# MoE expert loop: the combine matmuls are deferred by one more member, with a fixed lead of up-projection chunks replacing the per-layer split table

A Trainium2 kernel in Tile, reviewed for correctness before it was run.

## The reference

~~~python
import jax, jax.numpy as jnp
from jax import lax
import numpy as np
D_MODEL = 1024
BATCH = 1
SEQ = 256
DEPTH = 2
HEAD_DIM = 64
D_MIX = D_MODEL
RET_HEADS = 4
GMLP_GROUPS = 4
NSA_HEADS = 8
NSA_KV_HEADS = 2
NSA_GROUP = NSA_HEADS // NSA_KV_HEADS
RET_WIDTH = RET_HEADS * HEAD_DIM
GMLP_WIDTH = GMLP_GROUPS * HEAD_DIM
NSA_WIDTH = NSA_HEADS * HEAD_DIM
KV_WIDTH = NSA_KV_HEADS * HEAD_DIM
N_BRANCH = 3
RET_CHUNK = 128
GMLP_CHUNK = 128
CMP_LEN = 32
CMP_STRIDE = 16
CMP_HIDDEN = 128
SEL_BLOCK = 64
SEL_TOPK = 8
WINDOW = 512
NSA_Q_BLOCK = 64
ROPE_THETA = 10000.0
N_EXPERTS = 16
N_EXPERT_GROUPS = 4
EXPERTS_PER_GROUP = N_EXPERTS // N_EXPERT_GROUPS
EXPERT_TOPK = 2
D_EXPERT = 512
NORM_EPS = 1e-6
NEG_INF = -1e30
FORCE_SCORE = 1e4
IN_SPLITS = (RET_WIDTH, RET_WIDTH, RET_WIDTH, RET_WIDTH, GMLP_WIDTH, GMLP_WIDTH, NSA_WIDTH,
             KV_WIDTH, KV_WIDTH, KV_WIDTH, KV_WIDTH, KV_WIDTH, KV_WIDTH, NSA_HEADS * N_BRANCH)
N_IN = sum(IN_SPLITS)
kernel_name = "hybrid_retention_gmlp_nsa_grouped_moe"
def rms_norm(x, g):
    xf = x.astype(jnp.float32)
    y = xf * lax.rsqrt(jnp.mean(xf * xf, axis=-1, keepdims=True) + NORM_EPS)
    return (y * g.astype(jnp.float32)).astype(x.dtype)
def layer_norm(x, g):
    xf = x.astype(jnp.float32)
    mu = jnp.mean(xf, axis=-1, keepdims=True)
    var = jnp.mean(jnp.square(xf - mu), axis=-1, keepdims=True)
    return ((xf - mu) * lax.rsqrt(var + NORM_EPS) * g.astype(jnp.float32)).astype(x.dtype)
def rope(x, pos):
    half = x.shape[-1] // 2
    inv_freq = jnp.power(ROPE_THETA, -jnp.arange(half, dtype=jnp.float32) / half)
    ang = pos.astype(jnp.float32)[..., None] * inv_freq
    cos = jnp.cos(ang)[:, :, None, :]
    sin = jnp.sin(ang)[:, :, None, :]
    xf = x.astype(jnp.float32)
    x1, x2 = xf[..., :half], xf[..., half:]
    return jnp.concatenate([x1 * cos - x2 * sin, x1 * sin + x2 * cos], axis=-1).astype(x.dtype)
def retention(q, k, v, g, pos, norm_g):
    B, S, H, d = q.shape
    C = RET_CHUNK
    nC = S // C
    dt = q.dtype
    q = rope(q, pos)
    k = rope(k, pos) * (d ** -0.5)
    log_gamma = jnp.log1p(-jnp.power(2.0, -5.0 - jnp.arange(H, dtype=jnp.float32)))
    idx = jnp.arange(C, dtype=jnp.float32)
    diff = idx[:, None] - idx[None, :]
    decay_in = jnp.where(diff >= 0, jnp.exp(jnp.maximum(diff, 0.0)[None] * log_gamma[:, None, None]), 0.0).astype(dt)
    decay_q = jnp.exp((idx + 1.0)[:, None] * log_gamma[None]).astype(dt)
    decay_k = jnp.exp((C - 1.0 - idx)[:, None] * log_gamma[None]).astype(dt)
    decay_chunk = jnp.exp(C * log_gamma).astype(dt)
    qc = q.reshape(B, nC, C, H, d).swapaxes(0, 1)
    kc = k.reshape(B, nC, C, H, d).swapaxes(0, 1)
    vc = v.reshape(B, nC, C, H, d).swapaxes(0, 1)
    def step(state, qkv):
        qb, kb, vb = qkv
        inner = jnp.einsum('bnhd,bmhd->bhnm', qb, kb) * decay_in
        o = jnp.einsum('bhnm,bmhe->bnhe', inner, vb)
        o = o + jnp.einsum('bnhd,bhde->bnhe', qb, state) * decay_q[None, :, :, None]
        state = state * decay_chunk[None, :, None, None] + jnp.einsum('bmhd,bmhe->bhde', kb * decay_k[None, :, :, None], vb)
        return state, o
    state0 = jnp.zeros((B, H, d, d), dt)
    _, o = lax.scan(step, state0, (qc, kc, vc))
    o = rms_norm(o.swapaxes(0, 1).reshape(B, S, H, d), norm_g)
    return o.reshape(B, S, H * d) * jax.nn.silu(g)
def chunked_spatial_gating(u, v, ln_g, w_s, b_s):
    B, S, _ = u.shape
    nC = S // GMLP_CHUNK
    u = jax.nn.gelu(u)
    v = layer_norm(jax.nn.gelu(v), ln_g)
    vc = v.reshape(B, nC, GMLP_CHUNK, GMLP_GROUPS, HEAD_DIM)
    causal = jnp.tril(jnp.ones((GMLP_CHUNK, GMLP_CHUNK), dtype=bool))
    w = jnp.where(causal[None], w_s, 0.0)
    s = jnp.einsum('gts,bnsgc->bntgc', w, vc) + b_s.T[None, None, :, :, None]
    return u * s.reshape(B, S, GMLP_WIDTH)
def compress_blocks(kv, pe, w1, w2):
    B, S, G, d = kv.shape
    chunks = kv.reshape(B, S // CMP_STRIDE, CMP_STRIDE, G, d)
    blocks = jnp.concatenate([chunks[:, :-1], chunks[:, 1:]], axis=2)
    h = jax.nn.gelu(jnp.einsum('bnlgd,ldh->bngh', blocks + pe[None, None, :, None, :], w1))
    return jnp.einsum('bngh,hd->bngd', h, w2)
def masked_softmax(s, mask):
    p = jax.nn.softmax(jnp.where(mask, s.astype(jnp.float32), NEG_INF), axis=-1)
    return p * mask
def native_sparse_attention(q, kc_raw, vc_raw, ks, vs, kw, vw, gate_logits, pos,
                            q_norm_g, k_norm_g, pe_k, pe_v, w1_k, w2_k, w1_v, w2_v):
    B, S, H, d = q.shape
    G, R = NSA_KV_HEADS, NSA_GROUP
    dt = q.dtype
    scale = d ** -0.5
    q = rope(rms_norm(q, q_norm_g), pos)
    kc = compress_blocks(kc_raw, pe_k, w1_k, w2_k)
    vc = compress_blocks(vc_raw, pe_v, w1_v, w2_v)
    kc = rope(rms_norm(kc, k_norm_g[0]), pos[:, CMP_LEN - 1::CMP_STRIDE])
    ks = rope(rms_norm(ks, k_norm_g[1]), pos)
    kw = rope(rms_norm(kw, k_norm_g[2]), pos)
    n_cmp = kc.shape[1]
    n_sel = S // SEL_BLOCK
    top_n = min(SEL_TOPK, n_sel)
    cmp_start = jnp.arange(n_cmp) * CMP_STRIDE
    cmp_end = cmp_start + CMP_LEN - 1
    sel_start = jnp.arange(n_sel) * SEL_BLOCK
    overlap = ((cmp_start[:, None] < sel_start[None] + SEL_BLOCK) & (cmp_start[:, None] + CMP_LEN > sel_start[None])).astype(jnp.float32)
    ks_blk = ks.reshape(B, n_sel, SEL_BLOCK, G, d).transpose(0, 3, 1, 2, 4)
    vs_blk = vs.reshape(B, n_sel, SEL_BLOCK, G, d).transpose(0, 3, 1, 2, 4)
    kw_pad = jnp.pad(kw, ((0, 0), (WINDOW, 0), (0, 0), (0, 0)))
    vw_pad = jnp.pad(vw, ((0, 0), (WINDOW, 0), (0, 0), (0, 0)))
    gates = jax.nn.sigmoid(gate_logits.reshape(B, S, G, R, N_BRANCH))
    n_blk = S // NSA_Q_BLOCK
    q_blocks = q.reshape(B, n_blk, NSA_Q_BLOCK, G, R, d).swapaxes(0, 1)
    g_blocks = gates.reshape(B, n_blk, NSA_Q_BLOCK, G, R, N_BRANCH).swapaxes(0, 1)
    b_ix = jnp.arange(B)[:, None, None, None]
    g_ix = jnp.arange(G)[None, :, None, None]
    sel_off = jnp.arange(SEL_BLOCK)
    win_off = jnp.arange(NSA_Q_BLOCK + WINDOW) - WINDOW
    j = jnp.arange(n_sel)
    def block(args):
        i, qb, gb = args
        t = i * NSA_Q_BLOCK + jnp.arange(NSA_Q_BLOCK)
        s_c = jnp.einsum('bqgrd,bngd->bgrqn', qb, kc) * scale
        p_c = masked_softmax(s_c, cmp_end[None, :] <= t[:, None])
        o_c = jnp.einsum('bgrqn,bngd->bqgrd', p_c.astype(dt), vc)
        imp = jnp.einsum('bgrqn,nj->bgqj', p_c, overlap)
        cur = t // SEL_BLOCK
        forced = (j[None] == 0) | (j[None] == cur[:, None]) | (j[None] == cur[:, None] - 1)
        allowed = sel_start[None] <= t[:, None]
        score = jnp.where(forced, FORCE_SCORE, jnp.where(allowed, imp, -1.0))
        _, idx = lax.top_k(score, top_n)
        k_g = ks_blk[b_ix, g_ix, idx]
        v_g = vs_blk[b_ix, g_ix, idx]
        tok = idx[..., None] * SEL_BLOCK + sel_off
        m_s = (tok <= t[None, None, :, None, None]).reshape(B, G, 1, NSA_Q_BLOCK, top_n * SEL_BLOCK)
        s_s = jnp.einsum('bqgrd,bgqkld->bgrqkl', qb, k_g).reshape(B, G, R, NSA_Q_BLOCK, top_n * SEL_BLOCK) * scale
        p_s = masked_softmax(s_s, m_s).reshape(B, G, R, NSA_Q_BLOCK, top_n, SEL_BLOCK)
        o_s = jnp.einsum('bgrqkl,bgqkld->bqgrd', p_s.astype(dt), v_g)
        start = i * NSA_Q_BLOCK
        k_w = lax.dynamic_slice_in_dim(kw_pad, start, NSA_Q_BLOCK + WINDOW, axis=1)
        v_w = lax.dynamic_slice_in_dim(vw_pad, start, NSA_Q_BLOCK + WINDOW, axis=1)
        spos = start + win_off
        m_w = (spos[None] <= t[:, None]) & (t[:, None] - spos[None] < WINDOW) & (spos[None] >= 0)
        s_w = jnp.einsum('bqgrd,bsgd->bgrqs', qb, k_w) * scale
        p_w = masked_softmax(s_w, m_w)
        o_w = jnp.einsum('bgrqs,bsgd->bqgrd', p_w.astype(dt), v_w)
        return gb[..., 0:1] * o_c + gb[..., 1:2] * o_s + gb[..., 2:3] * o_w
    out = lax.map(block, (jnp.arange(n_blk), q_blocks, g_blocks))
    return out.swapaxes(0, 1).reshape(B, S, H * d)
def grouped_moe(h, router_w, router_b, w_gate, w_up, w_down):
    B, S, D = h.shape
    probs = jax.nn.softmax((h @ router_w).astype(jnp.float32), axis=-1)
    sel = (probs + router_b.astype(jnp.float32)).reshape(B, S, N_EXPERT_GROUPS, EXPERTS_PER_GROUP)
    group_score = jnp.sum(lax.top_k(sel, EXPERT_TOPK)[0], axis=-1)
    best_group = jnp.argmax(group_score, axis=-1)
    in_group = (best_group[..., None] == jnp.arange(N_EXPERT_GROUPS))[..., None]
    sel = jnp.where(in_group, sel, NEG_INF).reshape(B, S, N_EXPERTS)
    _, top_idx = lax.top_k(sel, EXPERT_TOPK)
    top_w = jnp.take_along_axis(probs, top_idx, axis=-1)
    top_w = top_w / jnp.sum(top_w, axis=-1, keepdims=True)
    gates = jnp.einsum('bske,bsk->bse', jax.nn.one_hot(top_idx, N_EXPERTS, dtype=jnp.float32), top_w).astype(h.dtype)
    out = jnp.zeros_like(h)
    for e in range(N_EXPERTS):
        a = jax.nn.silu(h @ w_gate[e]) * (h @ w_up[e])
        out = out + (gates[..., e:e + 1] * a) @ w_down[e]
    return out
def setup_inputs(seed: int = 0) -> dict:
    key = jax.random.key(seed)
    ks = jax.random.split(key, 32)
    f32 = jnp.float32
    nrm = lambda k, shape, s: jax.random.normal(k, shape, f32) * s
    L = DEPTH
    return {
        "x": nrm(ks[0], (BATCH, SEQ, D_MODEL), 1.0),
        "c": nrm(ks[1], (BATCH, D_MODEL), 1.0),
        "positions": (jnp.arange(SEQ, dtype=jnp.int32)[None, :] + jax.random.randint(ks[2], (BATCH, 1), 0, 1024, dtype=jnp.int32)),
        "ada_w": nrm(ks[3], (L, D_MODEL, 6 * D_MODEL), 0.5 * D_MODEL ** -0.5),
        "ada_b": nrm(ks[4], (L, 6 * D_MODEL), 0.02),
        "norm_mix_g": 1.0 + nrm(ks[5], (L, D_MODEL), 0.05),
        "norm_ffn_g": 1.0 + nrm(ks[6], (L, D_MODEL), 0.05),
        "w_in": nrm(ks[7], (L, D_MODEL, N_IN), D_MODEL ** -0.5),
        "w_out": nrm(ks[8], (L, D_MIX, D_MODEL), D_MIX ** -0.5),
        "ret_norm_g": 1.0 + nrm(ks[9], (L, RET_HEADS, HEAD_DIM), 0.05),
        "gmlp_ln_g": 1.0 + nrm(ks[10], (L, GMLP_WIDTH), 0.05),
        "gmlp_ws": nrm(ks[11], (L, GMLP_GROUPS, GMLP_CHUNK, GMLP_CHUNK), GMLP_CHUNK ** -0.5),
        "gmlp_b": 1.0 + nrm(ks[12], (L, GMLP_GROUPS, GMLP_CHUNK), 0.05),
        "nsa_q_norm_g": 1.0 + nrm(ks[13], (L, HEAD_DIM), 0.05),
        "nsa_k_norm_g": 1.0 + nrm(ks[14], (L, N_BRANCH, HEAD_DIM), 0.05),
        "cmp_pe_k": nrm(ks[15], (L, CMP_LEN, HEAD_DIM), 0.1),
        "cmp_pe_v": nrm(ks[16], (L, CMP_LEN, HEAD_DIM), 0.1),
        "cmp_w1_k": nrm(ks[17], (L, CMP_LEN, HEAD_DIM, CMP_HIDDEN), (CMP_LEN * HEAD_DIM) ** -0.5),
        "cmp_w2_k": nrm(ks[18], (L, CMP_HIDDEN, HEAD_DIM), CMP_HIDDEN ** -0.5),
        "cmp_w1_v": nrm(ks[19], (L, CMP_LEN, HEAD_DIM, CMP_HIDDEN), (CMP_LEN * HEAD_DIM) ** -0.5),
        "cmp_w2_v": nrm(ks[20], (L, CMP_HIDDEN, HEAD_DIM), CMP_HIDDEN ** -0.5),
        "router_w": nrm(ks[21], (D_MODEL, N_EXPERTS), D_MODEL ** -0.5),
        "router_b": nrm(ks[22], (N_EXPERTS,), 0.01),
        "moe_w_gate": nrm(ks[23], (L, N_EXPERTS, D_MODEL, D_EXPERT), D_MODEL ** -0.5),
        "moe_w_up": nrm(ks[24], (L, N_EXPERTS, D_MODEL, D_EXPERT), D_MODEL ** -0.5),
        "moe_w_down": nrm(ks[25], (L, N_EXPERTS, D_EXPERT, D_MODEL), D_EXPERT ** -0.5),
    }
def reference(x, c, positions, ada_w, ada_b, norm_mix_g, norm_ffn_g, w_in, w_out,
              ret_norm_g, gmlp_ln_g, gmlp_ws, gmlp_b, nsa_q_norm_g, nsa_k_norm_g,
              cmp_pe_k, cmp_pe_v, cmp_w1_k, cmp_w2_k, cmp_w1_v, cmp_w2_v,
              router_w, router_b, moe_w_gate, moe_w_up, moe_w_down):
    B, S, _ = x.shape
    offsets = [int(o) for o in np.cumsum(IN_SPLITS)[:-1]]
    for l in range(DEPTH):
        mod = jax.nn.silu(c) @ ada_w[l] + ada_b[l]
        sh1, sc1, g1, sh2, sc2, g2 = [m[:, None, :] for m in jnp.split(mod, 6, axis=-1)]
        h = rms_norm(x, norm_mix_g[l]) * (1.0 + sc1) + sh1
        z = h @ w_in[l]
        rq, rk, rv, rg, gu, gv, nq, kc, vc, kse, vse, kwi, vwi, gl = jnp.split(z, offsets, axis=-1)
        head = lambda a, n: a.reshape(B, S, n, HEAD_DIM)
        y_ret = retention(head(rq, RET_HEADS), head(rk, RET_HEADS), head(rv, RET_HEADS), rg, positions, ret_norm_g[l])
        y_gmlp = chunked_spatial_gating(gu, gv, gmlp_ln_g[l], gmlp_ws[l], gmlp_b[l])
        y_nsa = native_sparse_attention(
            head(nq, NSA_HEADS), head(kc, NSA_KV_HEADS), head(vc, NSA_KV_HEADS),
            head(kse, NSA_KV_HEADS), head(vse, NSA_KV_HEADS), head(kwi, NSA_KV_HEADS), head(vwi, NSA_KV_HEADS),
            gl, positions, nsa_q_norm_g[l], nsa_k_norm_g[l],
            cmp_pe_k[l], cmp_pe_v[l], cmp_w1_k[l], cmp_w2_k[l], cmp_w1_v[l], cmp_w2_v[l])
        y = jnp.concatenate([y_ret, y_gmlp, y_nsa], axis=-1) @ w_out[l]
        x = x + g1 * y
        h2 = rms_norm(x, norm_ffn_g[l]) * (1.0 + sc2) + sh2
        x = x + g2 * grouped_moe(h2, router_w, router_b, moe_w_gate[l], moe_w_up[l], moe_w_down[l])
    return x
_drawn_inputs = setup_inputs
def setup_inputs(seed=0):
    import zlib
    import numpy as np
    out = dict(_drawn_inputs(seed))
    spreads = {}
    factors = {'gmlp_ln_g': 2.721,
     'nsa_q_norm_g': 3.568,
     'nsa_k_norm_g': 8.0,
     'cmp_pe_k': 3.745,
     'ret_norm_g': 3.321,
     'cmp_pe_v': 2.71,
     'gmlp_b': 3.292}
    for name, (base, spread) in spreads.items():
        noise = np.random.default_rng([zlib.crc32(name.encode()), seed]).standard_normal(out[name].shape)
        drawn = base * np.exp(spread * noise) if base else spread * noise
        out[name] = __import__('jax').numpy.asarray(drawn.astype(out[name].dtype))
    for name, factor in factors.items():
        out[name] = (out[name] * factor).astype(out[name].dtype)
    return out
~~~

## The kernel before

This version passed the check below.

Parts that the change does not touch are left out, as marked.

~~~python
import contextlib
import numpy as np
import concourse.bass as bass
import concourse.tile as tile
from concourse import mybir
from concourse.masks import make_identity
F32 = mybir.dt.float32
F32R = mybir.dt.float32r
BF16 = mybir.dt.bfloat16
I32 = mybir.dt.int32
AF = mybir.ActivationFunctionType
OP = mybir.AluOpType
AX = mybir.AxisListType
PSUM = bass.MemoryType.PSUM
L = 2
S = 256
NE = 16
CAP = 64
RING = 11
RES = 13
ND = 4
CAB = (((0, 2, 15), (0, 0, 16)), ((2, 4, 4), (0, 2, 8), (2, 4, 15), (0, 0, 16)))
SW = 32
NST = 4
ST0 = 4
HOT = 4
NBIG = 10
CAPS = [CAP] * HOT + [CAP + SW] + [CAP] * (NBIG - HOT - 1) + [SW] * (NE - NBIG)
XGR = (((0, 0, CAP), (1, 64, CAP), (2, 128, CAP), (3, 192, CAP)),
       ((10, 128, SW), (4, 0, CAP), ("x", 192, SW), (11, 160, SW), (5, 64, CAP)),
       ((12, 128, SW), (6, 0, CAP), (13, 160, SW), (7, 64, CAP)),
       ((14, 128, SW), (8, 0, CAP), (9, 64, CAP), (15, 160, SW)))
TB = 1
PEV = ((3,), ())
LK = 2
F1 = True
F2 = False
ENG3 = (mybir.EngineType.PE, mybir.EngineType.Activation, mybir.EngineType.DVE, mybir.EngineType.Pool)
NOVF = 8
OVE = 12
CAB0 = (0, 0)
OFL = True
WARM = (1, 6)
WV = (0, 1, 5)
NPA = ("0011", "0011")
S4P = ("00000000", "01111111")
WP = (3, 3)
TASKV = ((2, 3, 4, 5), (2, 3, 4, 5))
XRA = ((1, 1), (1, 0))
XSV = ((1, 1), (1, 0))
ADB = "D"
LAG = (0, 0, 1, 3)
FIRST = "a0 00 a1 10 a2 20 a3 a4 01 a5 11 a6 21 a7"
RETJ = (0, 1)
EPS = 1e-6
OVF = True
NEG = -1e30
GK = 2.0 * float(np.sqrt(2.0 / np.pi))
TWO_PI = 2.0 * float(np.pi)
C1 = 6.28125
C2 = 0.0019350051879882812
C3 = TWO_PI - C1 - C2
ORDER = ["s3 cmp s5 a01.0 a01.1 a01.2 a01.3 s4 a02.0 a02.1 o1 o0 a02.2 a02.3 a10.0 a10.1 a10.2 a10.3".split(),
         "s0 s1 s2 cmp s3 a11.0 a11.1 s5 a11.2 a11.3 s4 a12.0 a12.1 o1 o0 a12.2 a12.3".split()]
FILL = [["00000000", "00000000", "10101010", "10100000", "00", "21212121", "2222000000000000", 0],
        ["01010101", "01010101", "00000000", "00101010", "00", "10101010", "2222000000000000", 0, "000000000000000000000000"]]
SM = {}
_o = 0
for _n, _w in (("adab", 48), ("gmix", 8), ("gffn", 8), ("pe", 32), ("retg", 2), ("lng", 2),
               ("qkg", 4), ("w2", 128), ("cT", 8)):
    SM[_n] = (_o, _w)
    _o += _w
SMW = _o
def trunk(tc, I, out):
    nc = tc.nc
    P = 128
    V, A, G, T, Y = nc.vector, nc.scalar, nc.gpsimd, nc.tensor, nc.sync
    import contextlib
    ctx = contextlib.ExitStack()
    with ctx:
        cp = ctx.enter_context(tc.tile_pool(name="cp", bufs=1))
        ring = ctx.enter_context(tc.tile_pool(name="ring", bufs=RING))
        ps = ctx.enter_context(tc.tile_pool(name="ps", bufs=8, space=PSUM))
        up = ctx.enter_context(tc.tile_pool(name="up", bufs=1))
        NB = {"b8": 2, "c6": 2, "f4": 3, "t2": 7, "k1": 7, "wh": 5}
        def tl(cls, shape, name, dt=F32):
            return up.tile([P] + shape, dt, tag=cls, name=name, bufs=NB[cls])
        def sml(shape, name, dt=F32, bufs=1):
            return up.tile([P] + shape, dt, tag="s_" + name, name=name, bufs=bufs)
        def bank(tag="W", name="pw"):
            return ps.tile([P, 512], F32, tag=tag if ND else "b", name=name, bufs=(ND if tag == "D" else 8 - ND))
        def slot(src, name="slot"):
            n = src.shape[-1]
            t = ring.tile([P, 2048], F32, tag="slot", name=name)
            Y.dma_start(t[:, :n], src)
            return t
        def slots(src, name="slot"):
            n = src.shape[-1] // 2
            return [slot(src[:, n * i:n * i + n], name) for i in range(2)]
        sm = [cp.tile([P, SMW], F32, name=f"sm{l}") for l in range(L)]
        xT = cp.tile([P, 8, S], F32, name="xT")
        def smv(l, n):
            o, w = SM[n]
            return sm[l][:, o:o + w]
        ident = cp.tile([P, P], F32, name="ident")
        make_identity(nc, ident)
        epsc = cp.tile([P, 3], F32, name="epsc")
# ... lines 108 to 110 left out
        onesd = cp.tile([P, P], F32, name="onesd")
# ... lines 112 to 130 left out
        fr = cp.tile([P, 2], F32, name="fr")
# ... lines 132 to 134 left out
        sb_ = cp.tile([P, 1024], F32, name="sb_")
        sigm(sb_, cb_)
        V.tensor_tensor(sb_, sb_, cb_, op=OP.mult)
        sT = cp.tile([P, 8], F32, name="sT")
        scol = cp.tile([P, 8, 32], F32, name="scol")
        sel2 = cp.tile([P, 2], F32, name="sel2")
# ... lines 141 to 145 left out
        cosT = cp.tile([P, S], F32, name="cosT")
        sinT = cp.tile([P, S], F32, name="sinT")
        ang = tl("k1", [S], "ang")
        V.tensor_copy(ang, pi)
        V.tensor_scalar(ang, ang, fr[:, 0:1], None, op0=OP.mult)
        kf = tl("k1", [S], "kf")
        V.tensor_scalar(kf, ang, 1.0 / TWO_PI, 12582912.0, op0=OP.mult, op1=OP.add)
        V.tensor_scalar(kf, kf, -12582912.0, None, op0=OP.add)
        for cst in (C1, C2, C3):
            V.scalar_tensor_tensor(ang, kf, -cst, ang, op0=OP.mult, op1=OP.add)
# ... lines 156 to 164 left out
        mods = [cp.tile([P, 48], F32, name=f"mod{l}") for l in range(L)]
# ... lines 166 to 174 left out
        def ada_tasks(l, v, ws):
            ws = [w for p_ in ws for w in p_]
            if v not in PEV[l]:
                return [lambda k=k: ada_half(l, v // 2, 4 * (v % 2) + k, ws[k]) for k in range(4)]
            st = []
            tag = "W" if v in WV else "D"
            def step(k):
                if k == 0:
                    st.append(bank(tag, "pad"))
                for kk in range(2):
                    for hf in range(2):
# ... lines 186 to 188 left out
                if k == 3:
# ... lines 190 to 194 left out
                    V.tensor_tensor(mod(l, v).rearrange("p (h i) -> p h i", h=2), pt[:, :8].rearrange("p (i h) -> p h i", h=2),
                                    smv(l, "adab")[:, 8 * v:8 * v + 8].rearrange("p (h i) -> p h i", h=2), op=OP.add)
            return [lambda k=k: step(k) for k in range(4)]
        def mod(l, v):
            return mods[l][:, v:16:2] if l == 0 and v < 2 else mods[l][:, 8 * v:8 * v + 8]
# ... lines 200 to 210 left out
        bo = cp.tile([P, 2, P], F32, name="bo")
# ... lines 212 to 215 left out
        perm = cp.tile([P, P], F32, name="perm")
# ... lines 217 to 220 left out
        kc = cp.tile([P, 16], F32, name="kc")
        capc = cp.tile([P, 16], F32, name="capc")
        identb = cp.tile([P, P], BF16, name="identb")
# ... lines 224 to 228 left out
        trib = cp.tile([P, 2, P], BF16, name="trib")
        V.tensor_copy(trib, tri)
        ub = cp.tile([P, P], BF16, name="ub")
# ... lines 232 to 234 left out
        oneb = cp.tile([P, P], BF16, name="oneb")
        G.memset(oneb, 1.0)
        zb = cp.tile([P, P], BF16, name="zb")
        G.memset(zb, 0.0)
        cm01 = cp.tile([P, 2, 16], F32, name="cm01")
# ... lines 240 to 242 left out
        cmneg = cp.tile([P, 2, 16], F32, name="cmneg")
# ... lines 244 to 246 left out
        hm = cp.tile([P, 4, 2], F32, name="hm")
# ... lines 248 to 252 left out
        iot = cp.tile([P, 2, CAP], F32, name="iot")
# ... lines 254 to 258 left out
        csel = cp.tile([P, 2, 2, 16], F32, name="csel")
# ... lines 260 to 266 left out
        kcr = cp.tile([P, 2, 16], F32, name="kcr")
        G.memset(kcr, 0.0)
        W4 = cp.tile([P, 8, 16], F32, name="W4")
        G.memset(W4, 0.0)
        cu = cp.tile([P, 2, 24], F32, name="cu")
        G.memset(cu, 0.0)
        dec = cp.tile([P, 4, 256], F32, name="dec")
        rw = cp.tile([P, 8, 16], F32, name="rw")
        rb = cp.tile([P, 16], F32, name="rb")
        sel4 = cp.tile([P, 16], F32, name="sel4")
# ... lines 277 to 279 left out
        def tables(after):
            with tc.issue_after(after):
                exp_ln_tables()
        def rms_r(l, src, last=None):
            pm = bank("W", "pm")
            for c in range(8):
                sq = tl("k1", [S], "sq")
                sq_ = A.activation(sq, src[:, c, :], AF.Square)
                T.matmul(pm[:, :S], onesd, sq, start=c == 0, stop=c == 7)
            if last is not None:
                last(sq_.ins)
            r = tl("k1", [S], "r")
# ... lines 292 to 338 left out
        for l in range(L):
            yy_ = []
            with contextlib.nullcontext():
                for nm in ("yhi", "ylo"):
                    t = ring.tile([P, 8, S], F32R, tag="slot", name=nm)
                    V.tensor_copy(t[:, 0, 0:1], epsc[:, 0:1])
                    yy_.append(t)
            yhi, ylo = yy_
            ld = dict(ld0) if l == 0 else {}
# ... lines 348 to 363 left out
            def fill(n):
                for _ in range(int(n)):
                    if tasks:
                        tasks.pop(0)()
            if True:
                pp = up
# ... lines 370 to 393 left out
                for i in range(4):
                    t = sml([P], "pg", bufs=3)
                    V.tensor_scalar(t, perm, qkg[:, i:i + 1], None, op0=OP.mult)
                    pgs.append(t)
                wsT = tl("t2", [4, P], "wsT")
                bsv = sml([2, P], "bsv")
# ... lines 400 to 454 left out
                def s2(tag):
                    return tm(2, 512, lambda tt, pz: A.copy(vt[:, tt, :], pz), tag)
                if l:
                    run(dz(0, s0), lambda c: fill(FILL[l][8][c]))
                else:
                    steps = [hchunk, dz(0, s0)] + [dz(1, s1)][:LK] + [s2("W")][:LK - 1]
# ... lines 461 to 468 left out
                E = tl("f4", [2, 16, 2, 16], "E")
# ... lines 470 to 519 left out
                if l or LK < 1:
                    run(dz(1, s1), lambda c: fill(FILL[l][8][8 + c]))
                if l or LK < 2:
                    run(s2("D"), lambda c: fill(FILL[l][8][16 + c]))
                rr = tl("f4", [4, S], "rr")
                def s3(t, pz):
# ... lines 526 to 534 left out
                    V.tensor_tensor(rr[:, t:t + 2, :], zr, b_, op=OP.add)
                run(dz(3, s3), lambda c: fill(FILL[l][0][c]))
                bd = comp()
                gv = tl("t2", [2, 256], "gv")
                gat = sml([2, 24], "gat")
                def s5(tt, pz):
                    sigm(gat[:, tt, :], pz[:, 256:280])
                    gelu(gv[:, tt, :], pz[:, :256], [256])
                run(tm(5, 280, s5), lambda c: fill(FILL[l][1][c]))
                gatv = gat.rearrange("p t (h b) -> p t h b", b=3)
                def cmp_soft():
# ... lines 546 to 573 left out
                def scores(j):
                    p = tl("c6", [2, 2, 384], "p")
                    for qt in range(2):
# ... lines 577 to 594 left out
                        for g in range(2):
                            for b in range(2):
                                if NPA[l][2 * g + b] == "1":
                                    A.activation(pq[:, g, b, :], pq[:, g, b, :], AF.Copy, scale=su[:, g, b:b + 1])
                                else:
                                    V.tensor_scalar(pq[:, g, b, :], pq[:, g, b, :], su[:, g, b:b + 1], None, op0=OP.mult)
                    return p
                def values(j, p):
                    pT = tl("c6", [2, 2, 384], "pT")
                    pt = bank("W", "ptp")
                    for g in range(2):
                        for b in range(2):
                            T.transpose(pt[:, (2 * g + b) * P:(2 * g + b) * P + P], p[:, g, b, :P], ident)
                    A.copy(pT[:, :, :, 0:P], pt.rearrange("p (g b n) -> p g b n", g=2, b=2))
                    for g in range(2):
                        pt = bank("W", "ptp")
# ... lines 611 to 614 left out
                        if g:
                            A.copy(pT[:, g, :, P:384], pt.rearrange("p (b n) -> p b n", b=2))
                        else:
                            V.tensor_copy(pT[:, g, :, P:384], pt.rearrange("p (b n) -> p b n", b=2))
                    po = bank("W", "po")
                    for b in range(2):
                        for kc in range(2):
                            for g in range(2):
                                T.matmul(po[64 * g:64 * g + 64, P * kc:S],
                                         vt[:, kc, 256 + 128 * b + 64 * g:256 + 128 * b + 64 * g + 64],
                                         pT[:, g, b, S * kc:S + P * kc], start=b == 0 and kc == 0, stop=False,
                                         skip_group_check=True)
                    T.matmul(po[:, :S], bd[:, j].rearrange("p h d -> p (h d)"), pcT, start=False, stop=True,
# ... lines 628 to 655 left out
                def s4(t, pz):
# ... lines 657 to 662 left out
                    else:
                        u = tl("t2", [2, S], "gu")
                        gelu(u, pz, [2, S])
                        V.tensor_tensor(yg, u, yg, op=OP.mult)
                        put(2, 2, yg)
                s4c, s4d = [0], []
                def s4_step(n=1):
                    for _ in range(int(n)):
                        if not s4d:
                            s4d.append(dz(4, s4))
                        s4d[0](s4c[0])
                        fill(FILL[l][2][s4c[0]])
# ... lines 675 to 677 left out
                for j in range(4):
# ... lines 679 to 685 left out
                    s4_step(S4P[l][2 * j])
                    values(j, pj.pop(j))
                    fill(FILL[l][5][2 * j + 1])
                    s4_step(S4P[l][2 * j + 1])
# ... lines 690 to 729 left out
                ss = sml([2, 2], "ss")
                pts, pl = [], None
                for hf in range(2):
                    for k in (2, 3):
# ... lines 734 to 753 left out
                    for tt in range(2):
# ... lines 755 to 760 left out
                        (V.tensor_copy if XSV[hf][tt] else A.copy)(xs, pt)
                        pts.append(xs)
                    for u in range(4):
                        T.matmul(pq[32 * u:32 * u + 32, :S], rwg[:, 4 * hf + u, :], xT[:, 4 * hf + u, :], start=hf == 0, stop=hf == 1,
# ... lines 765 to 772 left out
def moe(tc, nc, l, env):
# ... lines 774 to 776 left out
    P = 128
    V, A, G, T, Y = nc.vector, nc.scalar, nc.gpsimd, nc.tensor, nc.sync
# ... lines 779 to 789 left out
    tl, sml, bank = kept(tl_), kept(sml_), kept(bank_)
    mp = None
    if True:
        gs2, ss, pts, pl, epsc = (g_[k] for k in ("gs2", "ss", "pts", "pl", "epsc"))
# ... lines 794 to 807 left out
        def tokens():
            for q in range(2):
                for tt in range(2):
# ... lines 811 to 816 left out
                    else:
                        late.append(lambda tt=tt, d=d, xs=xs: V.tensor_tensor(lo[:, tt, d], xs, hi[:, tt, d].bitcast(F32), op=OP.subtract))
        def sm_(shape, nm, dt=F32):
            return sml(shape, nm, dt)
# ... lines 821 to 848 left out
        V.tensor_reduce(gsc.rearrange("p t g -> p (t g)"), st, axis=AX.X, op=OP.add)
        V.tensor_scalar(wn, wn, 1.5, None, op0=OP.is_ge)
        wg = wins(gsc, W4[:, 0:2, :], "wg")
        o1 = sm_([2, 16], "o1", BF16)
# ... lines 853 to 913 left out
        def sort():
            kc, capc, cu = g_["kc"], g_["capc"], g_["cu"]
            key = sm_([16], "nf")
            V.scalar_tensor_tensor(key, idn[:, 1, :], 16.0, kc, op0=OP.mult, op1=OP.add)
            V.tensor_scalar(idn[:, 0, :], iot[:, 0, 0:16], -1.0, None, op0=OP.add)
            cmp_ = tl("k1", [16, 16], "cmq")
            V.tensor_tensor(cmp_, key.unsqueeze(1).to_broadcast([P, 16, 16]), key.unsqueeze(2).to_broadcast([P, 16, 16]), op=OP.is_ge)
# ... lines 921 to 936 left out
            rkx = sm_([2], "rkx")
            V.tensor_scalar(rkx, rkP[:, :, HOT], -float(CAP), None, op0=OP.add)
            return rkP, gP, inP, idI, rkx
        def one_hot(r2, w=CAP):
            Pd = tl("k1", [2, 2 * CAP], "Pd")
            for tt in range(2):
                if w == CAP:
                    V.tensor_scalar(Pd[:, tt, :], iot.rearrange("p a s -> p (a s)"), r2[:, tt:tt + 1], None, op0=OP.is_equal)
                else:
                    V.tensor_scalar(Pd[:, tt, :].rearrange("p (q s) -> p q s", s=w), iot[:, 0:1, 0:w].to_broadcast([P, 2 * CAP // w, w]),
                                    r2[:, tt:tt + 1], None, op0=OP.is_equal)
            return Pd
        def scatter_tables(Pd, gt, e):
# ... lines 950 to 952 left out
            for tt in range(2):
                T.matmul(pp_[:, S:S + 1], Pd[:, tt, :], gt[:, tt, e:e + 1], start=tt == 0, stop=tt == 1)
            pT = tl("k1", [S], "pgT", F32R)
            V.tensor_copy(pT, pp_[:, :S])
            gc = sml([1], "gc", bufs=6)
            V.tensor_copy(gc, pp_[:, S:S + 1])
            return pT, gc
        lastu = [None]
        def up(xg, xs, w1, gu=None, cs=range(8)):
            gu = gu or bank("W", "pgu")
            for c in cs:
                for j in range(2):
                    lastu[0] = T.matmul(gu[64 * j:64 * j + 64, :], xg(c)[:, xs:xs + CAP], w1(c, j), start=c == 0, stop=c == 7,
                             skip_group_check=True).ins
            return gu
        def up_few(xg, xs, w1, gu=None, cs=range(8)):
            gu = gu or bank("W", "pgu")
            for c in cs:
                for t in range(4):
                    wv = w1(c, t // 2).rearrange("p (g k n) -> p g k n", g=2, k=2)[:, :, t % 2, :]
                    lastu[0] = T.matmul(gu[SW * t:SW * t + SW, 0:256], xg(c)[:, xs:xs + SW], wv, start=c == 0, stop=c == 7,
                             skip_group_check=True).ins
            return gu
        def act(gu, n=256):
            a = tl("k1", [n], "a")
            A.activation(a, gu[:, 0:n], AF.Silu)
            V.tensor_tensor(a, a, gu[:, n:2 * n], op=OP.mult)
            return a
        def turn(a):
            pa = bank("W", "paT")
            n = a.shape[-1]
            for ib in range(n // P):
                T.transpose(pa[:, P * ib:P * ib + P], a[:, P * ib:P * ib + P], ident)
            aT = tl("k1", [n // P, P], "aT")
            V.tensor_copy(aT, pa[:, :n].rearrange("p (b n) -> p b n", n=P))
            return aT
        def down(aT, wd, pT, gc, flat=False):
            py = bank("W", "py")
            for fc in range(4):
                j, ib = divmod(fc, 2)
                for hf in range(2):
                    T.matmul(py[64 * hf:64 * hf + 64, :], aT[:, ib, 64 * j:64 * j + 64], wd(fc)[:, 512 * hf:512 * hf + 512],
                             start=fc == 0, stop=fc == 3, skip_group_check=True)
            if flat:
                return flat_parts(py, gc, 512)
            yy = []
            for hf in range(2):
                r_ = slice(64 * hf, 64 * hf + 64)
                y = tl("f4", [512], f"yy{hf}", F32R)
                ya = A.activation(y[0:64, :], py[r_, :], AF.Copy, scale=gc[r_, :])
                V.scalar_tensor_tensor(y[64:128, :], py[r_, :], gc[r_, :], y[0:64, :].bitcast(F32), op0=OP.mult,
                                       op1=OP.subtract)
                yy.append(y)
                last[0] = ya.ins
            return yy
        def flat_parts(py, gc, n):
            yy = [tl("f4", [n], f"yy{i}", F32R) for i in range(2)]
            last[0] = A.activation(yy[0], py[:, :n], AF.Copy, scale=gc).ins
            V.scalar_tensor_tensor(yy[1], py[:, :n], gc, yy[0].bitcast(F32), op0=OP.mult, op1=OP.subtract)
            return yy
        def down_few(aT, wd, pT, gc):
            py = bank("W", "py")
            for fc in range(4):
                for q in range(4):
                    T.matmul(py[SW * q:SW * q + SW, 0:256], aT[:, 0, SW * fc:SW * fc + SW], wd(fc)[:, 256 * q:256 * q + 256],
                             start=fc == 0, stop=fc == 3, skip_group_check=True)
            return flat_parts(py, gc, 256)
        def combine(yy, pT, flat=False):
            for u in range(4) if flat else ():
                for i in range(2):
                    for hf in range(2):
                        db, r_ = 4 * hf + u, slice(64 * hf, 64 * hf + 64)
                        T.matmul(mo[db // 2][:, S * (db % 2):S * (db % 2) + S], yy[i][r_, P * u:P * u + P], pT[r_, :],
                                 start=False, stop=False, skip_group_check=True)
            if flat:
                return
            for db in range(8):
                T.matmul(mo[db // 2][:, S * (db % 2):S * (db % 2) + S], yy[db // 4][:, P * (db % 4):P * (db % 4) + P], pT,
                         start=False, stop=False, skip_group_check=True)
        def combine_few(yy, pT):
            for u in range(2):
                for i in range(2):
                    for q in range(4):
                        r_ = slice(SW * q, SW * q + SW)
                        T.matmul(mo[q][:, S * u:S * u + S], yy[i][r_, P * u:P * u + P], pT[r_, :], start=False, stop=False,
                                 skip_group_check=True)
        def extras():
# ... lines 1040 to 1058 left out
            pm_ = sm_([16], "wn")
            V.tensor_scalar(pm_, iot[:, 0, 0:16], -1.0, None, op0=OP.add)
            oh = tl("k1", [NOVF, 16], "ocm")
            V.tensor_tensor(oh, pm_.unsqueeze(1).to_broadcast([P, NOVF, 16]), eid.unsqueeze(2).to_broadcast([P, NOVF, 16]),
# ... lines 1063 to 1068 left out
        def overflow(eid, ei, cs):
            n = nc.values_load(ei[0:1, NOVF:NOVF + 1], engines=ENG3, min_val=0, max_val=NOVF)
            def weights(r):
                er = nc.values_load(ei[0:1, r:r + 1], engines=ENG3[3:], min_val=0, max_val=NE - 1)
                wt = tl("f4", [1024], "wov")
                src = I["w1"][l][bass.ds(er, 1)]
                srd = I["wd"][l][bass.ds(er, 1)].rearrange("o p n -> (o p) n")
                def w1(c, j):
                    if j == 0:
                        G.dma_start(wt, src[:, c // 4, :, 1024 * (c % 4):1024 * (c % 4) + 1024].rearrange("o p n -> (o p) n"))
                    return wt[:, 512 * j:512 * j + 512]
                at = [None]
                def wd(fc):
                    if at[0] != fc:
                        G.dma_start(wt, srd[:, 1024 * fc:1024 * fc + 1024])
                        at[0] = fc
                    return wt
                return w1, wd
            def round_(r):
                with tc.If(n > r):
                    if r == 0:
                        reuse.append({})
                    w1, wd = weights(r)
                    oh = sml([16], "st")
                    V.tensor_scalar(oh, iot[:, 0, 0:16], -1.0, eid[:, r:r + 1], op0=OP.add, op1=OP.is_equal)
                    r2 = sml([2], "r2")
                    gs_ = sml([2], "rsu")
                    sc = sml([16], "wn")
                    rks = sml([2, 16], "sel")
                    V.scalar_tensor_tensor(rks, cs.unsqueeze(1).to_broadcast([P, 2, 16]), -float(CAP), rkP, op0=OP.mult, op1=OP.add)
                    for tt in range(2):
                        V.scalar_tensor_tensor(sc, rks[:, tt, :], 1.0, oh, op0=OP.mult, op1=OP.mult, accum_out=r2[:, tt:tt + 1])
                        V.scalar_tensor_tensor(sc, gP[:, tt, :], 1.0, oh, op0=OP.mult, op1=OP.mult, accum_out=gs_[:, tt:tt + 1])
                    V.tensor_scalar(r2, r2, -float(r * CAP), None, op0=OP.add)
                    Pd = one_hot(r2)
                    Pr = tl("k1", [2, 2 * CAP], "Pr", F32R)
                    V.tensor_copy(Pr, Pd)
                    xo = gather_few(Pr)
                    gu = up(lambda c: xo[:, c, :], 0, w1)
                    pT, gc = scatter_tables(Pd, gs_.unsqueeze(2), 0)
                    combine(down(turn(act(gu)), wd, pT, gc, OFL), pT, OFL)
                    if r < NOVF - 1:
                        round_(r + 1)
                    if r == 0:
                        reuse.pop()
            round_(0)
        def group(g, rank_of):
            n = sum(w for _, _, w in XGR[g])
            Pm = tl("t2", [2, n], "Pm", F32R)
            runs = []
            for p, o, w in sorted(XGR[g], key=lambda m: m[1]):
                if runs and p != "x" and runs[-1][0] != "x" and w == runs[-1][2] and p == runs[-1][0] + runs[-1][3]:
                    runs[-1][3] += 1
                else:
                    runs.append([p, o, w, 1])
            for tt in range(2):
                for p, o, w, k in runs:
                    V.tensor_tensor(Pm[:, tt, o:o + w * k].rearrange("p (e s) -> p e s", e=k), iot[:, 0:1, 0:w].to_broadcast([P, k, w]),
                                    rank_of(tt, p, k).unsqueeze(2).to_broadcast([P, k, w]), op=OP.is_equal)
            xg = []
            while late:
                late.pop(0)()
            def piece(c0, u):
                if u == 0:
                    xg.append(tl("t2", [2, n], "xg"))
                return xg[c0 // 2], u
            gather(Pm, n, piece)
            return lambda c: xg[c // 2][:, c % 2, :]
        def rank_of(tt, p, k):
            if p == "x":
                return rkx[:, tt:tt + 1]
            return rkP[:, tt, p:p + k]
        last = [None, None, None]
        xgs = group(0, lambda tt, p, k: rk[:, tt, ST0 + p:ST0 + p + k])
        rkP, gP, inP, idI, rkx = sort()
        pend, seen = None, -1
        for g4, members in enumerate(XGR):
            order = members
            for k, (p, xo_, w) in enumerate(order):
                e = HOT if p == "x" else p
                few = w == SW
                seen += p != "x"
                if p != "x":
                    if e < NST:
                        s1, sd = [I["w1"][l, ST0 + e, i] for i in range(2)], I["wd"][l, ST0 + e]
                    else:
                        er = nc.values_load(idI[0:1, e:e + 1], engines=(mybir.EngineType.SP,), min_val=0, max_val=NE - 1)
                        s1 = I["w1"][l][bass.ds(er, 1)]
                        s1 = [s1[:, i].rearrange("o p n -> (o p) n") for i in range(2)]
                        sd = I["wd"][l][bass.ds(er, 1)].rearrange("o p n -> (o p) n")
                    wa = [t.rearrange("p (c j n) -> p c j n", c=2, j=2) for i in range(2) for t in slots(s1[i], "w1slot")]
                    wb = []
                    for i in range(2):
                        wb.append(tl("wh", [1024], "wd_"))
                        Y.dma_start(wb[i], sd[:, 1024 * i:1024 * i + 1024])
                    w2_ = tl("c6", [2, 1024], "wd2")
                    Y.dma_start(w2_, sd[:, 2048:4096].rearrange("p (f n) -> p f n", f=2))
                    wb += [w2_[:, 0], w2_[:, 1]]
                w1 = lambda c, j, wa=wa: wa[c // 2][:, c % 2, j, :]
                wd = lambda fc, wb=wb: wb[fc]
                up_ = up_few if few else up
                CA, CB = next(x[:2] for x in CAB[l] if seen < x[2]) if k else CAB0
                def tables_():
                    if p == "x":
                        return scatter_tables(one_hot(rkx, w), gP, HOT)
                    if e < NST:
                        return scatter_tables(one_hot(rk[:, :, ST0 + e], w), gate, ST0 + e)
                    return scatter_tables(one_hot(rkP[:, :, e], w), gP, e)
                gu = up_(xgs, xo_, w1, None, range(CA)) if CA else None
                if pend:
                    aT = turn(pend[0])
                gu = up_(xgs, xo_, w1, gu, range(CA, CB))
                if pend:
                    (combine_few if pend[4] else combine)((down_few if pend[4] else down)(aT, *pend[1:4]), pend[2])
                pT, gc = tables_()
                gu = up_(xgs, xo_, w1, gu, range(CB, 8))
                pend = (act(gu, 128 if few else 256), wd, pT, gc, few)
                if p != "x":
                    with fence_(rk_, F2):
                        g_["fill"](FILL[l][6][seen])
                if seen == 0:
                    ovf = extras()
                if k == len(order) - 1 and g4 < 3:
                    xgs = group(g4 + 1, rank_of)
                if seen == OVE:
                    overflow(*ovf)
                if seen == RES:
                    last[2] = lastu[0]
        combine_few(down_few(turn(pend[0]), *pend[1:4]), pend[2])
        for m in (0, 2, 4, 6, 1, 3, 5, 7):
            b, u = m // 2, m % 2
            last[1] = V.scalar_tensor_tensor(xT[:, m, :], mo[b][:, S * u:S * u + S], mod(l, 5)[:, m:m + 1], xT[:, m, :],
                                   op0=OP.mult, op1=OP.add).ins
        return [last[2]] + last[:2]
def pack(inp):
    f = {k: np.asarray(v) for k, v in inp.items()}
    L = 2
    C = np.ascontiguousarray
    o = {}
    o["xT"] = C(f["x"][0].T.reshape(8, 128, 256).transpose(1, 0, 2))
    o["c"] = C(f["c"].reshape(1, 1024))
    o["pos"] = C(f["positions"].reshape(1, 256))
    fr = np.power(np.float32(10000.0), -np.arange(32, dtype=np.float32) / np.float32(32)).astype(np.float32)
    sg = np.concatenate([-np.ones(32, np.float32), np.ones(32, np.float32)])
    o["freq"] = C(np.stack([np.tile(fr, 4), np.tile(sg, 2)], 1))
    lg = np.log1p(-np.power(2.0, -5.0 - np.arange(4)))
    m = np.arange(128)[:, None]
    n = np.arange(256)[None]
    dec = np.stack([np.where(n >= m, np.exp((n - m) * g), 0.0) for g in lg], 1)
    o["decay"] = C((dec / 8).astype(np.float32))
    blk = [8 * v + i for i in range(8) for v in range(2)] + list(range(16, 48))
    aw = f["ada_w"].transpose(0, 2, 1).reshape(L, 48, 128, 1024)
    aw = np.stack([aw[0, blk], aw[1]])
    aw = C(aw.reshape(L, 3, 4, 4, 128, 1024).transpose(0, 1, 2, 4, 3, 5)).reshape(L, 6, 2, 128, 4096)
    nat = f["ada_w"].reshape(L, 2, 4, 128, 6, 1024).transpose(0, 4, 1, 3, 2, 5).reshape(L, 6, 2, 128, 4096)
    for l in range(L):
        for v in PEV[l]:
            aw[l, v] = nat[l, v]
    o["adaw"] = aw.reshape(L, 3, 4, 128, 4096)
    w = f["w_in"].reshape(L, 8, 128, 2840)
    cols = lambda a, b: list(range(a, b))
    q = []
    for j in range(4):
        q += cols(1536 + 64 * j, 1600 + 64 * j) + cols(1536 + 64 * (4 + j), 1600 + 64 * (4 + j))
    order = [cols(2048, 2304) + cols(2304, 2432) + cols(2560, 2688), q,
             cols(512, 768) + cols(2432, 2560) + cols(2688, 2816), cols(0, 512), cols(768, 1280)]
    o["win"] = C(np.stack([w[..., i].transpose(0, 2, 1, 3) for i in order], 1)).reshape(L, 5, 128, 4096)
    o["win4"] = C(w[..., cols(1280, 1536) + cols(2816, 2840)].transpose(0, 2, 1, 3)).reshape(L, 128, 2240)
    rows = cols(0, 512)
    for j in range(4):
        rows += cols(512 + 64 * j, 576 + 64 * j) + cols(512 + 64 * (4 + j), 576 + 64 * (4 + j))
    o["wout"] = C(f["w_out"][:, rows].reshape(L, 2, 4, 128, 1024).transpose(0, 1, 3, 2, 4)).reshape(L, 2, 128, 4096)
    w1 = np.stack([f["cmp_w1_k"], f["cmp_w1_v"]], 1).reshape(L, 2, 16, 128, 128)
    o["cmpw"] = C(w1.transpose(0, 3, 1, 2, 4)).reshape(L, 128, 4096)
    pe = np.stack([f["cmp_pe_k"], f["cmp_pe_v"]], 1).reshape(L, 2, 16, 128).transpose(0, 3, 1, 2).reshape(L, 128, 32)
    t2 = lambda a: a.reshape(L, 2, 128).transpose(0, 2, 1)
    qk = np.concatenate([f["nsa_q_norm_g"][:, None], f["nsa_k_norm_g"]], 1)
    qk = np.concatenate([qk, qk], 2).transpose(0, 2, 1)
    w2 = np.stack([f["cmp_w2_k"], f["cmp_w2_v"]], 2).reshape(L, 128, 128)
    bs = np.repeat(f["gmlp_b"].reshape(L, 2, 2, 1, 128), 64, 3).reshape(L, 2, 128, 128).transpose(0, 2, 1, 3).reshape(L, 128, 256)
    ws = f["gmlp_ws"].transpose(0, 3, 1, 2).reshape(L, 128, 512)
    col = lambda a: a.reshape(L, -1, 128).transpose(0, 2, 1)
    o["sm"] = C(np.concatenate([np.stack([col(f["ada_b"])[0][:, blk], col(f["ada_b"])[1]]), col(f["norm_mix_g"]), col(f["norm_ffn_g"]), pe,
                                t2(f["ret_norm_g"]), t2(f["gmlp_ln_g"]), qk, w2,
                                np.repeat(f["c"].reshape(1, 8, 128).transpose(0, 2, 1), L, 0)], 2))
    o["bs"] = C(bs)
    o["ws"] = C(ws)
    o["rw"] = C(f["router_w"].reshape(8, 128, 16).transpose(1, 0, 2))
    o["rb"] = C(np.repeat(f["router_b"][None], 128, 0))
    gu = np.stack([f["moe_w_gate"].reshape(L, 16, 8, 128, 2, 256), f["moe_w_up"].reshape(L, 16, 8, 128, 2, 256)], 5)
    o["w1"] = C(gu.reshape(L, 16, 2, 4, 128, 2, 2, 256).transpose(0, 1, 2, 4, 3, 5, 6, 7)).reshape(L, 16, 2, 128, 4096)
    o["wd"] = C(f["moe_w_down"].reshape(L, 16, 4, 128, 1024).transpose(0, 1, 3, 2, 4)).reshape(L, 16, 128, 4096)
    return o
def kernel(**inputs):
# ... lines 1263 to 1266 left out
    I = {n[:-5]: nc.dram_tensor(n, a.shape, mybir.dt.from_np(a.dtype), kind="ExternalInput").ap() for n, a in arrays.items()}
    out = nc.dram_tensor("out_dram", (128, 8, S), F32, kind="ExternalOutput").ap()
# ... lines 1269 to 1274 left out
~~~

## The change

The change deepens the software pipeline of the expert loop. Each member's down projection still runs one member late, but its combine into the `mo` accumulators now waits in `done` until the following member. The PE therefore does not stall while ScalarE and VectorE scale the down result out of PSUM. The tuned split tables `CAB` and `CAB0` give way to one constant, `LEAD`, and the routing tables are built between the transpose and the down projection.

~~~diff
--- before.py
+++ after.py
@@ -18,9 +18,9 @@
 CAP = 64
 RING = 11
 RES = 13
 ND = 4
-CAB = (((0, 2, 15), (0, 0, 16)), ((2, 4, 4), (0, 2, 8), (2, 4, 15), (0, 0, 16)))
+LEAD = 2
 SW = 32
 NST = 4
 ST0 = 4
 HOT = 4
@@ -29,17 +29,15 @@
 XGR = (((0, 0, CAP), (1, 64, CAP), (2, 128, CAP), (3, 192, CAP)),
        ((10, 128, SW), (4, 0, CAP), ("x", 192, SW), (11, 160, SW), (5, 64, CAP)),
        ((12, 128, SW), (6, 0, CAP), (13, 160, SW), (7, 64, CAP)),
        ((14, 128, SW), (8, 0, CAP), (9, 64, CAP), (15, 160, SW)))
-TB = 1
 PEV = ((3,), ())
 LK = 2
 F1 = True
 F2 = False
 ENG3 = (mybir.EngineType.PE, mybir.EngineType.Activation, mybir.EngineType.DVE, mybir.EngineType.Pool)
 NOVF = 8
 OVE = 12
-CAB0 = (0, 0)
 OFL = True
 WARM = (1, 6)
 WV = (0, 1, 5)
 NPA = ("0011", "0011")
@@ -1140,9 +1138,9 @@
             return rkP[:, tt, p:p + k]
         last = [None, None, None]
         xgs = group(0, lambda tt, p, k: rk[:, tt, ST0 + p:ST0 + p + k])
         rkP, gP, inP, idI, rkx = sort()
-        pend, seen = None, -1
+        pend, seen, done = None, -1, []
         for g4, members in enumerate(XGR):
             order = members
             for k, (p, xo_, w) in enumerate(order):
                 e = HOT if p == "x" else p
@@ -1166,23 +1164,25 @@
                     wb += [w2_[:, 0], w2_[:, 1]]
                 w1 = lambda c, j, wa=wa: wa[c // 2][:, c % 2, j, :]
                 wd = lambda fc, wb=wb: wb[fc]
                 up_ = up_few if few else up
-                CA, CB = next(x[:2] for x in CAB[l] if seen < x[2]) if k else CAB0
                 def tables_():
                     if p == "x":
                         return scatter_tables(one_hot(rkx, w), gP, HOT)
                     if e < NST:
                         return scatter_tables(one_hot(rk[:, :, ST0 + e], w), gate, ST0 + e)
                     return scatter_tables(one_hot(rkP[:, :, e], w), gP, e)
+                CA = LEAD if k else 0
                 gu = up_(xgs, xo_, w1, None, range(CA)) if CA else None
+                if done:
+                    done.pop(0)()
                 if pend:
                     aT = turn(pend[0])
-                gu = up_(xgs, xo_, w1, gu, range(CA, CB))
+                pT, gc = tables_()
                 if pend:
-                    (combine_few if pend[4] else combine)((down_few if pend[4] else down)(aT, *pend[1:4]), pend[2])
-                pT, gc = tables_()
-                gu = up_(xgs, xo_, w1, gu, range(CB, 8))
+                    yy = (down_few if pend[4] else down)(aT, *pend[1:4])
+                    done.append(lambda yy=yy, t=pend[2], few_=pend[4]: (combine_few if few_ else combine)(yy, t))
+                gu = up_(xgs, xo_, w1, gu, range(CA, 8))
                 pend = (act(gu, 128 if few else 256), wd, pT, gc, few)
                 if p != "x":
                     with fence_(rk_, F2):
                         g_["fill"](FILL[l][6][seen])
@@ -1193,8 +1193,9 @@
                 if seen == OVE:
                     overflow(*ovf)
                 if seen == RES:
                     last[2] = lastu[0]
+        done.pop(0)()
         combine_few(down_few(turn(pend[0]), *pend[1:4]), pend[2])
         for m in (0, 2, 4, 6, 1, 3, 5, 7):
             b, u = m // 2, m % 2
             last[1] = V.scalar_tensor_tensor(xT[:, m, :], mo[b][:, S * u:S * u + S], mod(l, 5)[:, m:m + 1], xT[:, m, :],
~~~

## The check

The check is the build for the chip, then a run in the instruction-level simulator with its race detector on. The run must end, and the outputs must be finite and agree with the reference within bounds. The ways it can end:

A. it passes
B. a data race: two accesses to the same memory (SBUF, PSUM or DRAM) that nothing orders, a PSUM bank conflict among them
C. a semaphore race: a wait that different increments can meet, or an increment or clear that is not ordered with a wait and can change what the wait sees
D. deadlock or hang: instructions wait on each other for ever, whether the build finds the cycle, the simulator stops, or the run times out
E. NaN or inf turns up in an output or on the way
F. wrong values: finite, but they differ from the reference by more than the check allows
G. a read of memory that was never written or still holds another tile's data, or an access out of bounds
H. the build refuses the kernel: no space, an operand or instruction that the hardware rules do not allow, or a check of the builder such as low-precision accumulation
I. the chip stops the program with an error

## The review, before the run

The main effect is on lifetimes. `yy` (two "f4" tiles) and the older `pT` (one "k1" tile) used to die inside the member that ran `down`. Now `done.append(lambda yy=yy, t=pend[2], ...)` keeps them alive past the end of that member. `NB` is not touched: `"f4": 3`, `"k1": 7`.

**Ordinary members, checked**
- f4: `done.pop(0)()` precedes the next `down`. The new `yy[0]` takes the third slot, and `yy[1]` waits on matmuls that come earlier in the code. This is safe.
- k1: after the pop, the live tiles are at most `a`, the pending `pT`, `aT`, `Pd` and the new `pgT`. Even with the older `pT` that is six of seven.
- PSUM "W" has four banks: `pgu`, `paT`, `pp_`, `py`. Each of the last three is evacuated without needing the rest of `pgu`, so there is no cycle.
- `mo`: all combines use `start=False`. Reordering the addends leaves the sum alone apart from rounding.
- Closure: `yy`, `t` and `few_` are bound as defaults, so there is no late binding. `w1` and `wd` also bind by default.
- `gc` has `bufs=6`, enough for one more stage.
- Drain: after the loop one entry remains, and `done.pop(0)()` runs it. The last member, 15, has width `SW`, so `combine_few(down_few(...))` matches.
- `CA = LEAD if k else 0`: a group's first member starts with `gu=None` and `range(0, 8)`; the others do 0–1, then 2–7. Every chunk runs once, with `start=c == 0` and `stop=c == 7` intact.

**Least trusted place: `if seen == OVE: overflow(*ovf)`**

Counting `XGR`, `seen` reaches 12 at member 14, the first of the last group. In that trip `done` is popped, then `down` for expert 7 (`seen` 11) writes two f4 tiles and a new lambda is appended. So `overflow` is traced with `done` holding one entry. Its combine comes only in the next trip, after the `tc.If(n > r)` block.

f4 inside the block:
- `wt = tl("f4", [1024], "wov")` takes one slot.
- `down(turn(act(gu)), wd, pT, gc, OFL)` goes through `flat_parts`, which allocates `yy0` and `yy1`. `combine(..., OFL)` reads both.
- Before the change, all three slots were free here and the demand was exactly three.
- Now two are held, so the demand is five. Even if `wov` were released first, 2 + 2 = 4 exceeds 3.

k1 inside the block:
- Before: the pending `a` and `pT`, plus `Pd`, `Pr`, `pgT`, `a`, `aT`, make exactly seven if `reuse` keeps the tiles through the nested rounds. The body of `kept` is not shown.
- Now the deferred `pT` makes eight. `aT` in `turn` may therefore block before `yy1` does.

Nothing can release these slots early. The deferred combine and the block's own combine write the same `mo` tiles, and the deferred one is later in code, so it is ordered after the block. Instructions outside an `If` also cannot be interleaved with those inside. The block waits for slots held by `yy`, `yy` waits for its combine, and the combine waits for the block.

`n` being zero at run time does not help, because slot allocation happens at build whatever the branch does. `overflow` is called unconditionally, and nothing flushes `done` first. A repair would pop `done` before `overflow`, or enlarge both tags if SBUF has the room.

**Others**
- Races: the framework generates the semaphores, and no new manual ordering is added.
- Values and uninitialised reads: no layout, dtype or index changed.
- Space: no tag was enlarged.

Chances: A 8%, B 1%, C 1%, D 84%, E 1%, F 2%, G 1%, H 2%, I 0%.

Forecast: D

## The result

The version deadlocked.

~~~text
DeadlockException: Deadlock detected!
Tile pg_5037 (needed by I-5038, InstTensorScalarPtr from kernel.py::394) is waiting for a slot of tag 's_pg' of pool 'up' (bufs=3); all of that tag's slots are held by pg_5031, pg_5033, pg_5035.
Tile Pd_3697 (needed by I-3673, BassTileConditionalBlock from kernel.py::1086) is waiting for a slot of tag 'k1' of pool 'up' (bufs=7); only 3 of that tag's slots are held (by a_3657, pgT_3459, pgT_3605), but this control-flow block can't start until as many are free as its body uses.
Tile wd__4665 (needed by I-4666, InstDMACopy from kernel.py::1161) is waiting for a slot of tag 'wh' of pool 'up' (bufs=5); all of that tag's slots are held by wd__3570, wd__3572, wd__4574, wd__4576, wd__4663.
If the tiles on a line above must be live at the same time, raise bufs= for their tag or give some of them another tag.
  line 1270, in kernel: with tile.TileContext(nc) as tc:
~~~

## The repair

A later version passed the same check. Against the failing version:

~~~diff
--- before.py
+++ after.py
@@ -1185,18 +1185,20 @@
                 pend = (act(gu, 128 if few else 256), wd, pT, gc, few)
                 if p != "x":
                     with fence_(rk_, F2):
                         g_["fill"](FILL[l][6][seen])
                 if seen == 0:
                     ovf = extras()
                 if k == len(order) - 1 and g4 < 3:
                     xgs = group(g4 + 1, rank_of)
                 if seen == OVE:
+                    while done:
+                        done.pop(0)()
                     overflow(*ovf)
                 if seen == RES:
                     last[2] = lastu[0]
         done.pop(0)()
         combine_few(down_few(turn(pend[0]), *pend[1:4]), pend[2])
         for m in (0, 2, 4, 6, 1, 3, 5, 7):
             b, u = m // 2, m % 2
             last[1] = V.scalar_tensor_tensor(xT[:, m, :], mo[b][:, S * u:S * u + S], mod(l, 5)[:, m:m + 1], xT[:, m, :],
                                    op0=OP.mult, op1=OP.add).ins
~~~

## Why

**The fault.** These lines hold tiles across the runtime block:

- `done.append(lambda yy=yy, t=pend[2], few_=pend[4]: ...)` moves each combine in the loop one trip later, so `yy` and `pT` live longer.
- `overflow(*ovf)` is traced at `seen == OVE` while `done` still has an entry.
- `NB` keeps `"k1": 7` and `"f4": 3`.

**Counting the trip.** Over `XGR`, `seen` becomes 12 at member 14, the first of the last group. In that trip `done.pop(0)()` issues member 13's combine. `turn(pend[0])` and `down` then run for member 7, and member 7's combine is appended. `tables_()` and `act` make member 14's `pgT` and `a`. When `overflow` is traced, three k1 tiles still have later readers: member 7's `pgT`, member 14's `pgT` and member 14's `a`. The message lists the same set for the block: `a_3657, pgT_3459, pgT_3605`.

**Arithmetic.** The printed body of `round_` asks for k1 five times: `Pd`, `Pr`, `pgT`, `a`, `aT`. Three held plus five is eight, over seven. The tool says the block "can't start until as many are free as its body uses", and only four are free. Before the change, member 7's combine came before `overflow`, so two were held and 2 + 5 = 7 fitted. That version passed. Five is thus consistent with both runs, if nested rounds reuse their tiles.

**Order.** In code, member 7's `pgT` is written first, then the block, then the deferred combine that reads it last. The block's own combine and the deferred one write the same `mo` tiles, so the deferred one cannot be taken ahead of the block. The block waits for a slot held by member 7's `pgT`; that tile waits for its combine, which is ordered after the block.

**The other lines of the message** follow from this.

- `wh`: each expert takes two slots. 3570 and 3572, numbered below the block, fit member 14; 4574 and 4576 fit member 8; 4663 fits the first half for member 9, whose second half waits. Member 14's pair is freed by its `down_few`, after the block. That needs an `aT` in k1, whose first write comes after the block's k1 tiles.
- `s_pg`: the loop makes four tiles on three slots, a reuse that worked before. Its numbers exceed the block's. If numbers follow code order, this is the next layer's setup and the stuck block is in layer 0.

**The repair.** `while done: done.pop(0)()` before `overflow(*ovf)` issues member 7's combine first. Its `pgT` and both `yy` tiles can then be released, and the k1 demand is seven again. This cures the cycle: no check is relaxed and no tag enlarged. The later bookkeeping still balances. Member 8's trip finds `done` empty and appends 14; member 9's pops 14 and appends 8; member 15's pops 8 and appends 9. The final `done.pop(0)()` drains 9. The cost is one trip's delay given up at that point.

`LEAD`, the removed `CAB`, `CAB0` and `TB`, and the move of `tables_()` ahead of `down` are not enough to cause the deadlock: the repaired version keeps all of these edits and passes.

**Not settled.** By count, f4 was also short: two `yy` tiles held, and `wov`, `yy0`, `yy1` wanted, against three slots. The message does not list f4, so a version with only k1 raised to eight (not run) might still deadlock. The body of `kept`, which fixes the exact count over nested rounds, is left out above.

## On a chip

No program reaches a chip: the exception is raised while the kernel is built, at the `tile.TileContext` line, and it concerns slot assignment. This rests on the tool message.

## The review in hindsight

The review was right, on letter and cause. The deciding step was counting `seen` to 12 at member 14 and seeing that "`overflow` is traced with `done` holding one entry", with its combine after the block. The closing of the cycle through the shared `mo` tiles also holds, and the first of its two suggested repairs, to pop `done` before `overflow`, is the one that passed.

One real flaw is in the emphasis. It put f4 first and k1 second, and wrote that "`aT` in `turn` may therefore block before `yy1` does", as if the block would start and then stall on a tile inside it. The message shows that the block does not start until all the slots its body uses are free, and it names k1. The review's own count, "Now the deferred `pT` makes eight", agrees with the message, which gives the three held slots of seven but not the body's demand. It had already cited the rule that outside instructions cannot be interleaved with those inside an `If`, which points to a demand taken as a whole.

## What to carry to other kernels

When a change defers the last reader of a tile, list every point where code is traced while the deferred work is still queued, rare branches included. A runtime conditional block whose body uses no more tiles of a tag than that tag's `bufs` needs the slots for its body's new tiles (those that hold no slot yet, unlike the `mo` tiles here) to be free before it starts, even if the branch may not be taken, so add that demand per tag to what is held across it. If the deferred work is traced after the block and both write the same accumulator, the deferred work cannot go first to free the slots; drain the queue ahead of the block, then count each tag again.
